# A change to a kernel

A Trainium2 kernel in raw Bass. Each change is traced through the code before it is run; then its result is given, and at the end why.

## The inputs

From the reference program:

~~~python
D_MODEL = 1024
BATCH = 1
SEQ = 512
DEPTH = 2
GRID_W = 64
CHUNK = 128
EPS = 1e-6
MIX_WIDTH = D_MODEL
RET_HEADS = 8
RET_DH = (MIX_WIDTH // 2) // RET_HEADS
RET_WIDTH = RET_HEADS * RET_DH
ROPE_BASE = 10000.0
NA_HEADS = 8
NA_DH = (MIX_WIDTH // 2) // NA_HEADS
NA_WIDTH = NA_HEADS * NA_DH
NA_WIN_R = 8
NA_WIN_C = 16
NA_QBLK = 16
AB_IN_DIM = 4 * RET_WIDTH + 3 * NA_WIDTH
SSD_INNER = 2 * D_MODEL
SSD_HEADDIM = 64
SSD_HEADS = SSD_INNER // SSD_HEADDIM
SSD_GROUPS = 4
SSD_HPG = SSD_HEADS // SSD_GROUPS
SSD_STATE = 128
SSD_CONV = 5
SSD_XBC = SSD_INNER + 2 * SSD_GROUPS * SSD_STATE
SSD_IN_DIM = SSD_INNER + SSD_XBC + 2 * SSD_HEADS
FFN_DIM = 2816
FFN_CONV = 3
N_EVEN = (DEPTH + 1) // 2
N_ODD = DEPTH // 2
CHUNK_2 = 64
N_MIXERS = 4
N_A = len(range(0, DEPTH, N_MIXERS))
N_B = len(range(1, DEPTH, N_MIXERS))
N_C = len(range(2, DEPTH, N_MIXERS))
N_D = len(range(3, DEPTH, N_MIXERS))
Q_BLOCK = 128
MLA_HEADS = 16
MLA_NOPE = 64
MLA_ROPE = 32
MLA_V = 64
def setup_inputs(seed=0):
    out = dict(first_inputs(seed))
    for name, value in second_inputs(seed + 1).items():
        if name != "x":
            out[name + "_2"] = value
    return out
def setup_inputs(seed=0):
    import zlib
    import numpy as np
    out = dict(_drawn_inputs(seed))
    spreads = {}
    factors = {'c_conv_b': 2.952,
     'norm_mix_2': 6.07,
     'norm_ffn_2': 3.682,
     'mla_q_norm_2': 8.0,
     'mla_kv_norm_2': 8.0,
     'mla_q_gain_2': 8.0,
     'mla_k_gain_2': 8.0,
     'mlstm_head_norm_2': 8.0}
    for name, (base, spread) in spreads.items():
        noise = np.random.default_rng([zlib.crc32(name.encode()), seed]).standard_normal(out[name].shape)
        drawn = base * np.exp(spread * noise) if base else spread * noise
        out[name] = __import__('jax').numpy.asarray(drawn.astype(out[name].dtype))
    for name, factor in factors.items():
        out[name] = (out[name] * factor).astype(out[name].dtype)
    return out
~~~

## The kernel

This version passes the check below. Parts that the changes do not touch are left out, as marked.

~~~python
import math
from contextlib import ExitStack
import numpy as np
import concourse.bass as bass
from concourse import mybir
F32 = mybir.dt.float32
F32R = mybir.dt.float32r
ALU = mybir.AluOpType
ACT = mybir.ActivationFunctionType
AX = mybir.AxisListType
P = 128
SEQ = 512
DM = 1024
KT = DM // P
# ... lines 15 to 17 left out
BLOCK = 8 * P
# ... lines 19 to 31 left out
NGATE = FGATE + ML_HEADS
# ... lines 33 to 35 left out
STREAM = [("ab_in", 28), ("ab_out", 8), ("up0", 44), ("down0", 22), ("c_in", 41), ("c_out", 16),
# ... lines 37 to 55 left out
TABLES = {"base": [("ident", P), ("ones", P)],
          "ab": [("blk64", P), ("rot", P), ("cos", SEQ), ("sin", SEQ), ("dist", WIDE - 1), ("namask", 3 * 256)],
# ... lines 58 to 61 left out
def shape_tables():
# ... lines 63 to 73 left out
    def angles(half, base_row, rows):
        inv = (f(1.0) / (f(10000.0) ** (np.arange(half, dtype=f) / f(half)))).astype(f)
        ang = np.arange(SEQ, dtype=f)[:, None] * inv[None, :]
        cos, sin = np.cos(ang).T.astype(f), np.sin(ang).T.astype(f)
        c, s = np.zeros((P, SEQ), f), np.zeros((P, SEQ), f)
        for r in range(rows):
            c[base_row + r], s[base_row + r] = cos[r % half], sin[r % half]
        return c, s
    cos, sin = angles(32, 0, P)
# ... lines 83 to 92 left out
    t = {"ident": np.eye(P), "ones": np.ones((P, P)),
         "blk64": (p // HD == np.arange(P)[None, :] // HD) / HD, "rot": rotation(32, P, 0),
         "cos": cos, "sin": sin, "dist": np.arange(WIDE - 1)[None, :] - 384 - p,
# ... lines 96 to 100 left out
    def __init__(self, base, r=None, step=4):
        self.base, self.r, self.step = base, r, step
# ... lines 103 to 108 left out
    def value(self, mult=1, plus=0):
        b = self.base * mult + plus
        return b if self.r is None else self.r * (self.step * mult) + b
def tiles(eng, lo, hi, group=4):
    trips = (hi - lo) // group
    if trips >= 2:
        with eng.Fori(0, trips) as r:
            for c in range(group):
                yield At(lo + c, r, group)
        lo += trips * group
    for m in range(lo, hi):
        yield At(m)
def build(nc, A, stop=None):
    with ExitStack() as ctx:
        sems = {}
        def sem(name):
            if name not in sems:
                sems[name] = ctx.enter_context(nc.semaphore(name))
            return sems[name]
# ... lines 128 to 130 left out
        def place(name, n, dt=F32, at=None):
            if at is None:
                at = top[0]
                top[0] += (n + 7) // 8 * 8
            assert at + n <= words, (name, at, n, words)
            return nc.alloc_sbuf_tensor_at(name, [P, n], dt, offset=base_byte + 4 * at), at
        xT, _ = place("xT", KT * SEQ)
# ... lines 138 to 140 left out
        hnhi, hn_at = place("hnhi", KT * SEQ, F32R)
        hnlo, _ = place("hnlo", KT * SEQ, F32R)
        ahi, a_at = place("ahi", 2 * SEQ, F32R)
        alo, _ = place("alo", 2 * SEQ, F32R)
        mT, m_at = place("mT", KT * SEQ)
# ... lines 146 to 152 left out
        over_hn, _ = place("over_hn", 2 * KT * SEQ, at=hn_at)
        cq_parts, _ = place("cq_parts", 6 * SEQ, F32R, at=m_at)
        over_a, _ = place("over_a", 4 * SEQ, at=a_at)
        ident, ones = base_t[:, 0:P], base_t[:, P:2 * P]
        bank = [ctx.enter_context(nc.psum_tensor(f"bank{i}", [P, SEQ], F32)) for i in range(8)]
        def tile(m, lo=0, hi=P):
            if isinstance(m, At):
                if m.r is None:
                    m = m.base
                else:
                    return arena[lo:hi, bass.ds(m.value(SEQ), SEQ)]
            return arena[lo:hi, m * SEQ:(m + 1) * SEQ]
# ... lines 165 to 172 left out
        def mt(m):
            return mT[:, m * SEQ:(m + 1) * SEQ]
        def table_map(kind, at):
            out = {}
            for n, w in TABLES[kind]:
                out[n] = at
                at += w
# ... lines 180 to 183 left out
        AB_T = table_map("ab", 28 * SEQ)
        NA_BIAS = 28 * SEQ + TABLE_WORDS["ab"]
# ... lines 186 to 189 left out
        def const(v, lo=0, hi=P):
# ... lines 191 to 199 left out
        act_order, dve_order = ordered("act_order"), ordered("dve_order")
# ... lines 201 to 205 left out
        def sp_stream(sp):
            sp_load(sp, At(2))
            sp_load(sp, At(3))
            for i in tiles(sp, 4, NBLOCKS):
# ... lines 210 to 220 left out
        def dve_split(dve, i):
            if i.base >= NBLOCKS:
                return
            slot, part = i.base % 4, i.base % 2
            dve.wait_ge(sem("w_hi"), i.value(1, 1))
            dve.tensor_tensor(wlo[:, part * BLOCK:(part + 1) * BLOCK], wraw[:, slot * BLOCK:(slot + 1) * BLOCK],
                              whi[:, part * BLOCK:(part + 1) * BLOCK], ALU.subtract).then_inc(sem("w_lo"), 1)
        def w_parts(i, c, n=P):
            at = (i.base % 2) * BLOCK + c
            return whi[:, at:at + n], wlo[:, at:at + n]
        def three(pe, out, w, a, start, stop):
            (wh, wl), (ah, al) = w, a
            pe.matmul(out, wh, ah, start=start, stop=False)
            pe.matmul(out, wh, al, start=False, stop=False)
            return pe.matmul(out, wl, ah, start=False, stop=stop)
        def hn_parts(k):
            return hnhi[:, k * SEQ:(k + 1) * SEQ], hnlo[:, k * SEQ:(k + 1) * SEQ]
        def act_exp_ln(act):
            act.preload_act_table_set("natural_log_exp_and_others")
        NORM_G = [("mix_pre", 0), ("ffn_pre", 0), ("mix_pre", 8), ("ffn_pre", 8),
                  ("mix2", 0), ("ffn2", 0), ("mix2", 8), ("ffn2", 8)]
        def act_rsqrt(act, src, dst, scale, eps, done, lo=0, hi=P):
            act_order(act, act.activation(dst, src, ACT.Ln, bias=const(eps, lo, hi), scale=scale))
            act.activation(dst, dst, ACT.Exp, scale=-0.5).then_inc(sem(done), 1)
        def act_norm(act, n):
            g, g0 = NORM_G[n]
            for m in range(KT):
                if n == 0:
                    if m == 0:
                        act.wait_ge(sem("cols_loaded"), 16)
                    if m % 4 == 0:
                        act.wait_ge(sem(f"x_loaded{m // 4}"), 16)
# ... lines 253 to 258 stand in the diff
            dve.wait_ge(sem("norm_hi"), 8 * n + m + 1)
            dve.scalar_tensor_tensor(out=hn_parts(m)[1], in0=xt(m), scalar=col(g, g0 + m), in1=hn_parts(m)[0],
                                     op0=ALU.mult, op1=ALU.subtract).then_inc(sem("hn_ready"), 1)
        def dve_norm_sum(dve, n):
            for m in range(1, KT):
                dve.wait_ge(sem("norm_sq"), 8 * n + m + 1)
                ins = dve.tensor_tensor(mt(0), mt(0), mt(m), ALU.add)
                if m < KT - 1:
                    dve_order(dve, ins)
                else:
                    ins.then_inc(sem("norm_added"), 1)
        def pe_norm_sum(pe, n):
            if n == 0:
                pe.wait_ge(sem("base_loaded"), 16)
            pe.wait_ge(sem("norm_added"), n + 1)
            pe.matmul(bank[4][:, :], ones, mt(0), start=True, stop=True).then_inc(sem("norm_sum"), 1)
        def act_norm_rstd(act, n):
            act.wait_ge(sem("norm_sum"), n + 1)
# ... lines 277 to 282 stand in the diff
            dve_norm_sum(dve, norm)
        def dve_scaled(dve, name, m, norm, out, done, scale=None, view=None, hi=P):
            wait_up(dve, name, m)
            if m.base == 0:
                dve.wait_ge(sem("norm_rstd"), norm + 1)
            src, by = bank[m.base % 4][0:hi, :], rstd[0:hi, :]
            if view:
                src, by = src.rearrange(view, r=ROWS), by.rearrange(view, r=ROWS)
            if scale is None:
                dve.tensor_tensor(out, src, by, ALU.mult).then_inc(sem(done), 1)
            else:
                dve.scalar_tensor_tensor(out=out, in0=src, scalar=scale, in1=by, op0=ALU.mult, op1=ALU.mult)\
                    .then_inc(sem(done), 1)
        def pe_up(pe, name, norm, segments, between=None):
            b0 = FIRST[name]
            for lo, hi, read, more in segments:
                for m in tiles(pe, lo, hi):
                    i = m + b0
                    pe.wait_ge(sem("w_lo"), i.value(1, 1))
                    if read:
                        pe.wait_ge(sem(read), m.value(1, more))
                    for k in range(KT):
                        if m.base == 0:
                            pe.wait_ge(sem("hn_ready"), 8 * norm + k + 1)
                        mm = three(pe, bank[m.base % 4][:, :], w_parts(i, k * P), hn_parts(k), k == 0, k == KT - 1)
                    mm.then_inc(sem("w_used"), 1)
                    if m.r is None and m.base == 1:
                        pe_norm_sum(pe, norm)
                    if between and m.r is None:
                        between(pe, m.base)
        def wait_up(eng, name, m):
            eng.wait_ge(sem("w_used"), m.value(1, FIRST[name] + 1))
        def act_high(act, name, k):
# ... lines 316 to 325 left out
        def act_down(act, name, K, begun):
# ... lines 327 to 329 left out
            for lo, hi in ((1, 4), (4, K - 1), (K - 1, K)):
                for k in tiles(act, lo, hi):
# ... lines 332 to 334 left out
        def dve_down(dve, name, K, begun):
# ... lines 336 to 338 left out
            for lo, hi in ((1, 4), (4, K - 1), (K - 1, K)):
                for k in tiles(dve, lo, hi):
# ... lines 341 to 343 left out
        def pe_down(pe, name, K, d, free):
            b0 = FIRST[name]
            for lo, hi in ((0, 1), (1, K - 1), (K - 1, K)):
                for k in tiles(pe, lo, hi):
# ... lines 348 to 351 left out
                    for m in (4, 5, 6, 7, 0, 1, 2, 3) if lo == 0 else range(KT):
                        if lo == 0:
                            free(pe, m)
                        mm = three(pe, bank[m][:, :], w_parts(k + b0, m * P), a, lo == 0, lo == K - 1)
                        if lo == K - 1:
                            mm.then_inc(sem("down_done" if m < KT - 1 else "w_used"), 1)
                    if lo < K - 1:
                        mm.then_inc(sem("w_used"), 1)
            if d < 4:
                pe_post(pe, d)
        def wait_down(eng, name, K, d, m):
            if m < KT - 1:
# ... lines 364 to 368 left out
        def act_post(act, name, K, d):
            for m in range(KT):
# ... lines 371 to 374 left out
        def pe_post(pe, d):
            pe.wait_ge(sem("post_added"), d + 1)
            for m in (0, KT - 2, KT - 1):
                pe.wait_ge(sem("post_sq"), 8 * d + m + 1)
                mm = pe.matmul(bank[0][:, :], ones, post_sq(m), start=m == 0, stop=m == KT - 1)
            mm.then_inc(sem("post_sum"), 1)
        def dve_post(dve, name, K, d, g, g0):
# ... lines 382 to 384 left out
            for m in range(1, KT - 2):
                dve.wait_ge(sem("post_sq"), 8 * d + m + 1)
                ins = dve.tensor_tensor(post_sq(0), post_sq(0), post_sq(m), ALU.add)
                if m < KT - 3:
                    dve_order(dve, ins)
# ... lines 390 to 392 left out
            for m in range(KT + 2):
                if m == 0:
                    dve.tensor_tensor(mt(0), mt(0), rstd[:, :], ALU.mult).then_inc(sem("post_unit"), 1)
                elif m < KT:
# ... lines 397 to 400 left out
        def pool_post(pool, d):
            for m in range(KT):
                pool.wait_ge(sem("post_unit"), 8 * d + m + 1)
                pool.tensor_tensor(xt(m), xt(m), mt(m), ALU.add).then_inc(sem("x_ready"), 1)
        def dve_add(dve, name, K, d):
            for m in range(KT + 1):
                if m < KT:
                    wait_down(dve, name, K, d, m)
                    dve.tensor_tensor(xt(m), xt(m), bank[m][:, :], ALU.add).then_inc(sem("x_ready"), 1)
# ... lines 410 to 418 left out
        def cbuf(m):
            c = (m.base % 4) * SEQ
            return mT[:, c:c + SEQ]
        def ubuf(m):
            c = (4 + m.base % 4) * SEQ
            return mT[:, c:c + SEQ]
        def act_ffn_up(act, f):
            b0 = FIRST[f"up{f}"]
            for lo, hi in ((0, 4), (4, 40), (40, 44)):
                for m in tiles(act, lo, hi):
# ... lines 429 to 441 left out
        def dve_ffn_up(dve, f):
            b0 = FIRST[f"up{f}"]
            for lo, hi in ((0, 4), (4, 40), (40, 44)):
                for m in tiles(dve, lo, hi):
# ... lines 446 to 455 left out
                    dve.scalar_tensor_tensor(out=c[:, 1:SEQ], in0=u[:, 0:SEQ - 1], scalar=col("fw", m + 132 * f),
                                             in1=c[:, 1:SEQ], op0=ALU.mult, op1=ALU.add).then_inc(sem("ffn_left"), 1)
                    dve.wait_ge(sem("ffn_left"), m.value(1, 44 * f + 1))
                    dve.scalar_tensor_tensor(out=c[:, 0:SEQ - 1], in0=u[:, 1:SEQ], scalar=col("fw", m + (132 * f + 88)),
                                             in1=c[:, 0:SEQ - 1], op0=ALU.mult, op1=ALU.add).then_inc(sem("ffn_conv"), 1)
# ... lines 461 to 465 left out
        def pe_ffn_up(pe, f, norm):
            pe_up(pe, f"up{f}", norm, [(0, 4, None, 0), (4, 44, "ffn_u", 44 * f - 3)])
        def act_mlp_up(act, f):
            b0 = FIRST[f"mlp_up{f}"]
            for lo, hi in ((0, 4), (4, MLP_TILES - 4), (MLP_TILES - 4, MLP_TILES)):
                for m in tiles(act, lo, hi):
# ... lines 472 to 478 left out
        def dve_mlp_up(dve, f):
            b0 = FIRST[f"mlp_up{f}"]
            for lo, hi in ((0, 4), (4, MLP_TILES - 4), (MLP_TILES - 4, MLP_TILES)):
                for m in tiles(dve, lo, hi):
# ... lines 483 to 492 left out
        def pe_mlp_up(pe, f, norm):
            pe_up(pe, f"mlp_up{f}", norm, [(0, 4, None, 0), (4, 32, "mlp_relu", 32 * f - 3)])
        def dve_softplus(dve, k, y, t, stages=(0, 1, 2, 3)):
# ... lines 496 to 499 left out
            if 1 in stages:
                dve.wait_ge(sem("sp_exp"), k + 1)
                dve.tensor_scalar(w, u, 1.0, None, ALU.add).then_inc(sem("sp_w"), 1)
                dve.wait_ge(sem("sp_w"), k + 1)
                dve_order(dve, dve.tensor_scalar(c, w, 1.0, None, ALU.subtract))
                dve_order(dve, dve.tensor_tensor(c, u, c, ALU.subtract))
            if 2 in stages:
                dve_order(dve, dve.reciprocal(r, w))
            if 3 in stages:
                dve_order(dve, dve.tensor_tensor(c, c, r, ALU.mult))
                dve.wait_ge(sem("sp_ln"), k + 1)
                dve_order(dve, dve.tensor_tensor(l, l, c, ALU.add))
                dve.scalar_tensor_tensor(out=y, in0=y, scalar=0.0, in1=l, op0=ALU.max, op1=ALU.add)\
# ... lines 513 to 522 left out
        def pe_softmax(pe, n0, items, probs, turned, first, before, hook):
# ... lines 524 to 530 left out
            def turn(n):
# ... lines 532 to 537 left out
                for c in range(0, w, P):
                    mm = pe.transpose(bank[2 + n % 2][:, c:c + P], probs(n)[:, c:c + P], ident)
                mm.then_inc(sem("item_transposed"), 1)
            def values(n):
# ... lines 542 to 544 left out
                for c, v in enumerate(it["v"]):
                    mm = pe.matmul(it["out"], v, turned(n)[:, c * P:(c + 1) * P], start=c == 0, stop=c == len(it["v"]) - 1)
                mm.then_inc(sem("item_valued"), 1)
# ... lines 548 to 575 left out
        def dve_softmax(dve, n0, items, biased, probs, stat, ready, hook):
            N = len(items)
            for n in range(N + 2):
                if n < N:
# ... lines 580 to 585 left out
                    dve_order(dve, dve.tensor_tensor_reduce(out=biased(n)[:, 0:w], in0=bank[n % 2][:, 0:w], in1=it["bias"],
                                                            scale=1.0, scalar=NEG, op0=ALU.add, op1=ALU.max,
                                                            accum_out=stat(2, n)))
                    dve.tensor_scalar(stat(0, n), stat(2, n), -1.0, None, ALU.mult).then_inc(sem("item_max"), 1)
                if n >= 2:
# ... lines 591 to 593 left out
                    dve_order(dve, dve.reciprocal(stat(3, m), stat(1, m)))
# ... lines 595 to 600 left out
        RV, RG, NQ, NK, NV = 8, 12, 16, 20, 24
        SHIFT = [0, 64, 128, 192, 256, 320, 384]
        KEY0 = [0, 64, 192, 256]
        vs_ret = over_hn[:, 0:4 * SEQ]
        vs_na = over_hn[:, 4 * SEQ:11 * SEQ]
        ab = {n: arena[:, a:a + w] for (n, w), a in zip(TABLES["ab"], [AB_T[n] for n, _ in TABLES["ab"]])}
        def ret_table(h):
            a = 11 * SEQ + (h % 2) * (WIDE - 1)
            return over_hn[:, a:a + WIDE - 1]
        ret_arg = mT[:, 0:WIDE - 1]
        def ret_probs(n):
            a = 1024 + (n % 3) * SEQ
            return mT[:, a:a + SEQ]
        def na_biased(n):
            return mT[:, (n % 2) * 256:(n % 2 + 1) * 256]
        def na_probs(n):
            a = 2560 + (n % 4) * 256
            return mT[:, a:a + 256]
        def na_turned(n):
            a = (3584 if n % 4 < 2 else 512) + (n % 2) * 256
            return mT[:, a:a + 256]
        def na_table(h, v, n=1):
            a = (h % 2) * 768 + v * 256
            return over_a[:, a:a + n * 256]
        def act_ab_up(act):
            for lo, hi in ((0, 4), (4, 12), (12, 16), (16, 28)):
                for m in tiles(act, lo, hi):
                    if m.base == 0:
                        act_first_split(act, "ab_in", 0)
                    act_split(act, m + (FIRST["ab_in"] + 2))
                    if lo == 12:
                        act.wait_ge(sem("ab_read"), m.value(1, 1))
# ... lines 633 to 639 stand in the diff
                    if lo < 16:
                        dve_scaled(dve, "ab_in", m, 0, tile(m), "ab_read")
# ... lines 642 to 683 stand in the diff
            def value(n):
                h, t = n // 4, n % 4
# ... lines 686 to 692 stand in the diff
                          ret_probs(n), start=t == 0, stop=t == 3).then_inc(sem("ret_valued"), 1)
            for n in range(33):
                if n < 32:
                    h, t = n // 4, n % 4
                    lo, hi = rows(h)
                    pe.wait_ge(sem("rot_done"), 4 + h // 2 + 1)
                    if n >= 2:
# ... lines 700 to 705 stand in the diff
            lg = cols[:, COL["lgam"]:COL["lgam"] + 16]
            dve.wait_ge(sem("cols_loaded"), 16)
            t = [over_a[:, i * 16:(i + 1) * 16] for i in range(5)]
            dve_order(dve, dve.tensor_scalar(lg, lg, -1.0, None, ALU.mult))
            dve_softplus(dve, 0, lg, t)
            def arg(h):
                if h >= 1:
                    dve.wait_ge(sem("ret_arg"), h)
                if h >= 2:
                    dve.wait_ge(sem("ret_probs"), 4 * (h - 1))
                dve_order(dve, dve.tensor_scalar(ret_arg, ab["dist"], col("lgam", 8 + h), -1.0, ALU.mult, ALU.mult))
                dve.scalar_tensor_tensor(out=ret_table(h), in0=ab["dist"], scalar=col("lgam", h), in1=ret_arg,
                                         op0=ALU.mult, op1=ALU.max).then_inc(sem("ret_arg"), 1)
            arg(0)
            for n in range(32):
                h, t = n // 4, n % 4
                if t == 1 and h < 7:
                    arg(h + 1)
                dve.wait_ge(sem("ret_table"), h + 1)
                dve.wait_ge(sem("ret_scored"), n + 1)
                if n >= 3:
                    dve.wait_ge(sem("ret_valued"), n - 2)
                dve.scalar_tensor_tensor(out=ret_probs(n), in0=bank[n % 2][:, :], scalar=HD ** -0.5,
                                         in1=ret_table(h)[:, 384 - t * P:896 - t * P], op0=ALU.mult, op1=ALU.mult)\
                    .then_inc(sem("ret_probs"), 1)
# ... lines 731 to 736 stand in the diff
                if h >= 1 and h % 2 == 0:
                    j = h // 2 - 1
                    act.wait_ge(sem("ret_valued"), 8 * (j + 1))
                    act.activation(tile(RV + j), bank[2 + j % 2][:, :], ACT.Copy).then_inc(sem("ret_out"), 1)
        def gn_pe(pe, n):
            j, s = divmod(n, 6)
            if j < 4 and s == 0:
                pe.wait_ge(sem("ret_out"), j + 1)
                pe.matmul(bank[4][:, :], ab["blk64"], tile(RV + j), start=True, stop=True).then_inc(sem("gn_mean"), 1)
            if j < 4 and s == 3:
                pe.wait_ge(sem("gn_sq"), j + 1)
                pe.matmul(bank[5][:, :], ab["blk64"], sq[:, 0:SEQ], start=True, stop=True).then_inc(sem("gn_var"), 1)
        def gn_dve(dve, n):
            j, s = divmod(n, 6)
            y = tile(RV + j) if j < 4 else None
            if j < 4 and s == 1:
                dve.wait_ge(sem("gn_mean"), j + 1)
                dve.tensor_tensor(y, y, bank[4][:, :], ALU.subtract).then_inc(sem("gn_centered"), 1)
            if j < 4 and s == 5:
                dve.wait_ge(sem("gn_rstd"), j + 1)
                dve.wait_ge(sem("ret_gate"), j + 1)
                dve_order(dve, dve.tensor_tensor(y, y, rstd[:, :], ALU.mult))
                dve.scalar_tensor_tensor(out=y, in0=y, scalar=col("gn_g", j), in1=tile(RG + j), op0=ALU.mult,
                                         op1=ALU.mult).then_inc(sem("gn_done"), 1)
        def gn_act(act, n):
            j, s = divmod(n, 6)
            if j < 4 and s == 2:
                act.wait_ge(sem("gn_centered"), j + 1)
                act.activation(sq[:, 0:SEQ], tile(RV + j), ACT.Square).then_inc(sem("gn_sq"), 1)
            if j < 4 and s == 4:
                act.wait_ge(sem("gn_var"), j + 1)
                if j:
                    act.wait_ge(sem("gn_done"), j)
                act_rsqrt(act, bank[5][:, :], rstd[:, :], 1.0, EPS, "gn_rstd")
        def na_free(n):
            h, b = divmod(n, 4)
            def free(pe):
                if h % 2 == 0 and b == 0 and h >= 4:
                    pe.wait_ge(sem("na_out"), h // 2 - 1)
            return free
        NA_ITEMS = []
        for n in range(32):
            h, b = divmod(n, 4)
            lo, hi = rows(h)
            NA_ITEMS.append({
                "w": 256, "q": tile(NQ + h // 2, lo, hi)[:, b * P:(b + 1) * P],
                "k": tile(NK + h // 2, lo, hi)[:, KEY0[b]:KEY0[b] + 256], "bias": na_table(h, (0, 1, 1, 2)[b]),
                "v": [vs_na[:, i * SEQ + h * HD:i * SEQ + (h + 1) * HD] for i in (SHIFT.index(KEY0[b]), SHIFT.index(KEY0[b] + P))],
                "out": bank[6 + h // 2 % 2][lo:hi, b * P:(b + 1) * P], "free": na_free(n)})
        def na_collect(act, n):
            if n % 8 == 7:
                j = n // 8
                act.wait_ge(sem("item_valued"), n + 1)
                act.activation(tile(NV + j).rearrange("p (r c) -> p c r", r=ROWS),
                               bank[6 + j % 2][:, :].rearrange("p (c r) -> p c r", r=ROWS), ACT.Copy)\
                    .then_inc(sem("na_out"), 1)
        def pool_na_tables(pool):
            pool.wait_ge(sem("tables_loaded"), 16)
            pool.wait_ge(sem("bias_loaded"), 16)
            pool.wait_ge(sem("sp_done"), 1)
            for h in range(8):
                if h >= 2:
                    pool.wait_ge(sem("item_max"), 4 * (h - 1))
                for v, shift in enumerate((16, 8, 0)):
                    a = NA_BIAS + h * RPB_READ + shift * 15
                    pool.tensor_tensor(wide(na_table(h, v), [8, SPAN], [1, ROWS]),
# ... lines 803 to 824 stand in the diff
            dve_softmax(dve, 0, NA_ITEMS, na_biased, na_probs, stat, ready, gn_dve)
        def ab_ready(eng, k):
            if k.base < 4:
                eng.wait_ge(sem("gn_done"), k.base + 1)
            else:
                eng.wait_ge(sem("na_out"), k.base - 3)
        def ab_src(k):
            return tile(RV + k.base) if k.base < 4 else tile(NV + k.base - 4)
        def ab_free(pe):
            pe.wait_ge(sem("gn_done"), 4)
            pe.wait_ge(sem("item_turned"), 32)
            pe.wait_ge(sem("na_out"), 4)
        XC, BM, CM = 16, 32, 36
        step_f = arena[:, SSD_T["stepF"]:SSD_T["stepF"] + WIDE]
        step_b = arena[:, SSD_T["stepB"]:SSD_T["stepB"] + WIDE]
        qkm = [mT[:, i * 640:(i + 1) * 640] for i in range(4)]
        SMALL = SSD_T["stepF"] + TABLE_WORDS["step"] + 1024
        dt_s, cs_s, la_s = (arena[:, SMALL + i * 256:SMALL + (i + 1) * 256] for i in range(3))
        ssd_dt, ssd_la, ssd_cs = (tile(28 + i, 0, 64) for i in range(3))
        ssd_tmp = [tile(31 + i, 0, 64) for i in range(5)]
        def ssd_exp(n):
            a = 8 * SEQ + (n % 2) * 640
            return over_hn[:, a:a + 640]
        def ssd_probs(n):
            a = 8 * SEQ + 1280 + (n % 2) * 640
            return over_hn[:, a:a + 640]
        def ssd_clamped(h):
            return mT[:, 3072:4096] if h % 2 else over_hn[:, 8 * SEQ + 2560:8 * SEQ + 2560 + 1024]
        def ssd_row(h, d=0, n=1):
            if h % 3 == 2:
                a = SSD_T["stepF"] + TABLE_WORDS["step"] + d * SEQ
                return arena[:, a:a + n * SEQ]
# ... lines 857 to 867 left out
        def pe_c_up(pe):
            def between(pe, m):
                pe_dt(pe, {4: 0, 5: 1, 7: 2}.get(m))
            pe_up(pe, "c_in", 2, [(0, 1, None, 0), (1, 4, None, 0), (4, 9, "c_read", -3)] + [(9, 17, "c_read", -3), (17, 21, "c_read", -3), (21, 41, "c_raw", -20)],
                  between)
        def act_c_up(act):
# ... lines 874 to 887 left out
            for m in tiles(act, 9, 17):
# ... lines 889 to 898 left out
            for lo, hi in C_PARTS[3:]:
                for m in tiles(act, lo, hi):
# ... lines 901 to 914 left out
        def pool_c_up(pool):
            for lo, hi in C_PARTS[3:]:
                for m in tiles(pool, lo, hi):
                    pool.wait_ge(sem("c_raw"), m.value(1, -16))
                    pool.tensor_tensor(ubuf(m), ubuf(m), rstd[:, :], ALU.mult).then_inc(sem("c_u"), 1)
        def dve_c_up(dve):
            b0 = FIRST["c_in"]
            def taps(m):
                c, u = cbuf(m), ubuf(m)
                dve.wait_ge(sem("c_center"), m.value(1, -16))
                for i, (tap, s) in enumerate(((1, -1), (0, -2), (3, 1), (4, 2))):
# ... lines 926 to 928 left out
                    dve.scalar_tensor_tensor(out=o, in0=a, scalar=col("cw", m + (24 * tap - 17)), in1=o, op0=ALU.mult,
                                             op1=ALU.add).then_inc(sem("c_conv" if i == 3 else "c_tap"), 1)
# ... lines 931 to 938 left out
            for m in tiles(dve, 9, 17):
                dve_split(dve, m + (b0 + 2))
                dve_scaled(dve, "c_in", m, 2, tile(m + -1), "c_read")
            for lo, hi in C_PARTS[3:]:
                for m in tiles(dve, lo, hi):
# ... lines 944 to 947 left out
        def dve_dt(dve, m):
            if m == 0:
                dve.wait_ge(sem("c_read"), 1)
                dve_order(dve, dve.tensor_scalar(ssd_dt, ssd_dt, col("dtb", 0, 0, 64), None, ALU.add))
# ... lines 952 to 973 left out
        def pe_dt(pe, stage):
            if stage == 0:
                pe.wait_ge(sem("la_done"), 1)
                for i, src in enumerate((ssd_dt, ssd_la)):
                    for t in range(NT):
                        mm = pe.transpose(bank[4 + i][:, t * 64:(t + 1) * 64], src[:, t * P:(t + 1) * P], ident[0:64, 0:64])
                    mm.then_inc(sem("dt_turned"), 1)
            if stage == 1:
                pe.wait_ge(sem("dt_s"), 2)
                pe.wait_ge(sem("tables_loaded"), 32)
                for d in range(2):
                    for t in range(NT):
                        a = 385 - d - t * P
                        mm = pe.matmul(bank[6][32 * d:32 * d + 32, :], la_s[:, t * 64 + 32 * d:t * 64 + 32 * d + 32],
                                       step_f[:, a:a + SEQ], start=t == 0, stop=t == NT - 1)
                mm.then_inc(sem("cs_banked"), 1)
            if stage == 2:
                pe.wait_ge(sem("cs_row"), 2)
                for t in range(NT):
                    mm = pe.transpose(bank[7][:, t * 64:(t + 1) * 64], ssd_cs[:, t * P:(t + 1) * P], ident[0:64, 0:64])
                mm.then_inc(sem("cs_banked"), 1)
        def pool_decays(pool):
# ... lines 996 to 1010 left out
            for h in range(SSD_HEADS):
# ... lines 1012 to 1016 left out
                pool.tensor_tensor(ssd_clamped(h).rearrange("p (d t j) -> p d t j", d=2, t=NT),
                                   ssd_row(h, 0, 2).rearrange("p (d t j) -> p d t j", d=2, t=NT),
                                   wide(cs_s[:, h:h + 1], [32, 2], [64, NT], [0, P]), ALU.add).then_inc(sem("ssd_raised"), 1)
# ... lines 1020 to 1027 left out
        def pe_ssd(pe):
# ... lines 1029 to 1046 left out
            def prepare(g, i):
# ... lines 1048 to 1058 left out
                for j in range(4):
                    mm = pe.transpose(bank[4 + n % 2][:, j * P:(j + 1) * P], tile(XC + 4 * g + j)[:, t * P:(t + 1) * P], ident)
                mm.then_inc(sem("ssd_xturned"), 1)
# ... lines 1062 to 1120 left out
        def dve_ssd(dve):
            def gate(j):
                y = tile(XC + j)
                dve.wait_ge(sem("ssd_valued"), 8 * (j + 1))
                dve.scalar_tensor_tensor(out=y, in0=y, scalar=col("dskip", j), in1=bank[6 + j % 2][:, :], op0=ALU.mult,
                                         op1=ALU.add).then_inc(sem("ssd_y"), 1)
# ... lines 1127 to 1180 left out
        vs_mla = mT
# ... lines 1182 to 1189 left out
        def krope(lo=R0, hi=R1):
# ... lines 1191 to 1193 left out
        def mla_rq(n, hi=MLA_QK):
# ... lines 1195 to 1252 left out
        def dve_rope_key(dve):
# ... lines 1254 to 1258 left out
            dve.wait_ge(sem("tables_loaded"), 48)
            dve_order(dve, dve.tensor_tensor(mla_tmp(0)[R0:R1, :], bank[6][R0:R1, :], mla["msin"][R0:R1, :], ALU.mult))
            dve_order(dve, dve.tensor_tensor(krope(), krope(), mla["mcos"][R0:R1, :], ALU.mult))
            dve.tensor_tensor(krope(), krope(), mla_tmp(0)[R0:R1, :], ALU.add).then_inc(sem("krope"), 1)
        def pe_mla_up(pe):
            def between(pe, m):
                if m == 4:
                    pe_latent_sums(pe, 0)
            pe_up(pe, "mla_d", 4, [(0, 4, None, 0), (4, 6, "mla_raw", -3)], between)
# ... lines 1268 to 1281 left out
        def pe_mla_proj(pe):
            def project(i):
# ... lines 1284 to 1290 left out
                for k in range(kt):
                    mm = three(pe, bank[i % 4][0:w, :], w_parts(At(b), c + k * w, w), latent_parts(k0 + k), k == 0, k == kt - 1)
                mm.then_inc(sem("w_used" if LAST[i] else "proj_done"), 1)
            def sums(i):
# ... lines 1295 to 1311 left out
                else:
# ... lines 1313 to 1318 left out
                    for t in range(NT):
                        mm = pe.transpose(bank[4 + j % 2][:, t * P:(t + 1) * P], mla_v(j)[:, t * P:(t + 1) * P], ident)
                    mm.then_inc(sem("mv_banked"), 1)
            for i in range(33):
                if i < 32:
                    project(i)
                if i == 0:
                    pe.wait_ge(sem("krope"), 2)
                    pe.wait_ge(sem("tables_loaded"), 48)
# ... lines 1328 to 1375 left out
        def dve_mla_proj(dve):
            for i in range(33):
# ... lines 1378 to 1382 left out
                if j < 16:
# ... lines 1384 to 1387 left out
                    dve_order(dve, dve.tensor_tensor(q, q, mla["mcos"][R0:R1, :], ALU.mult))
                    dve.wait_ge(sem("q_sin"), j + 1)
                    dve_order(dve, dve.tensor_tensor(q, q, mla_tmp(j)[R0:R1, :], ALU.add))
# ... lines 1391 to 1455 left out
        vs_ml = mT
# ... lines 1457 to 1471 left out
        def act_ml_up(act):
# ... lines 1473 to 1475 left out
            for lo, hi in ((1, 9), (9, 17), (17, 25)):
                if lo == 17:
                    act.preload_act_table(ACT.Sigmoid)
                for m in tiles(act, lo, hi) if lo > 1 else map(At, range(lo, hi)):
# ... lines 1480 to 1485 left out
        def pe_ml_up(pe):
            def between(pe, m):
                pe_ml_gates(pe, {5: 0, 6: 1, 8: 2}.get(m))
            pe_up(pe, "ml_in", 6, [(0, 1, None, 0), (1, 4, None, 0), (4, 9, "ml_read", -3), (9, 25, "ml_read", -3)], between)
        def dve_ml_up(dve):
# ... lines 1491 to 1496 left out
            for lo, hi in ((1, 9), (9, 25)):
                for m in tiles(dve, lo, hi) if lo > 1 else map(At, range(lo, hi)):
# ... lines 1499 to 1502 left out
        def dve_ml_gates(dve, m):
            if m == 1:
                dve.wait_ge(sem("ml_tanh"), 1)
                dve_order(dve, dve.tensor_scalar(ml_g, ml_g, GATE_CAP, None, ALU.mult))
                dve_order(dve, dve.tensor_scalar(ml_f, ml_g, -1.0, None, ALU.mult))
            if m <= 4:
                dve_softplus(dve, 2, ml_f, ml_tmp, (m - 1,))
        def dve_ml_weights(dve):
# ... lines 1511 to 1513 left out
            dve.tensor_tensor(w_s.rearrange("p (t g) -> p t g", t=NT), cv, gv, ALU.add).then_inc(sem("ml_w"), 1)
        def pe_ml_gates(pe, stage):
            if stage == 0:
                pe.wait_ge(sem("sp_done"), 3)
                for i, src in enumerate((ml_g, ml_f)):
                    for t in range(NT):
                        mm = pe.transpose(bank[4 + i][:, t * NGATE:(t + 1) * NGATE], src[:, t * P:(t + 1) * P],
                                          ident[0:NGATE, 0:NGATE])
                    mm.then_inc(sem("ml_turned"), 1)
            if stage == 1:
                pe.wait_ge(sem("ml_small"), 2)
                pe.wait_ge(sem("tables_loaded"), 64)
                for t in range(NT):
                    a = 385 - t * P
                    mm = pe.matmul(bank[6][0:NGATE, :], f_s[:, t * NGATE:(t + 1) * NGATE], step_f[:, a:a + SEQ],
                                   start=t == 0, stop=t == NT - 1)
                mm.then_inc(sem("ml_turned"), 1)
            if stage == 2:
                pe.wait_ge(sem("ml_c"), 1)
                for t in range(NT):
                    mm = pe.transpose(bank[7][:, t * NGATE:(t + 1) * NGATE], ml_c[:, t * P:(t + 1) * P], ident[0:NGATE, 0:NGATE])
                mm.then_inc(sem("ml_turned"), 1)
# ... lines 1536 to 1563 left out
        def pe_ml(pe):
            pe.wait_ge(sem("ml_read"), 25)
            for i in range(8):
# ... lines 1567 to 1569 left out
                for j in range(4):
                    mm = pe.transpose(bank[2 + i % 2][:, j * P:(j + 1) * P], tile(8 + 4 * half + j)[:, t * P:(t + 1) * P], ident)
                mm.then_inc(sem("ml_vbanked"), 1)
# ... lines 1573 to 1643 left out
        def dve_ml(dve):
# ... lines 1645 to 1651 left out
            def gate(h):
                dve.wait_ge(sem("ml_rstd"), h + 1)
                for i in range(2):
                    y = tile(8 + 2 * h + i)
                    dve_order(dve, dve.scalar_tensor_tensor(out=y, in0=y, scalar=col("hnorm", 2 * h + i), in1=ml_r(h),
# ... lines 1657 to 1659 left out
            def clamp(n):
# ... lines 1661 to 1663 left out
                dve.tensor_scalar(ml_clamped(n), bc_ml[:, h * SEQ + t * P:h * SEQ + (t + 1) * P],
                                  w_s[:, t * 4 + h:t * 4 + h + 1], CAP, ALU.add, ALU.min).then_inc(sem("ml_clamped"), 1)
# ... lines 1666 to 1669 left out
            for n in range(16):
# ... lines 1671 to 1673 left out
                dve.wait_ge(sem("tables_loaded"), 64)
# ... lines 1675 to 1741 left out
        def _(sp):
# ... lines 1743 to 1752 left out
            for m in range(KT):
                sp.wait_ge(sem("x_ready"), 56 + m + 1)
                sp.dma_start(A["out"][m * P:(m + 1) * P, :], xt(m)).then_inc(sem("out_stored"), 16)
            sp.wait_ge(sem("out_stored"), 16 * KT)
        @block.gpsimd
        def _(pool):
# ... lines 1759 to 1761 left out
            pool.dma_start(arena[:, AB_T["blk64"]:AB_T["blk64"] + TABLE_WORDS["ab"]], A["t_ab"])\
                .then_inc(sem("tables_loaded"), 16)
# ... lines 1764 to 1767 left out
            pool.dma_start(arena[:, SSD_T["stepF"]:SSD_T["stepF"] + TABLE_WORDS["step"]], A["t_step"])\
                .then_inc(sem("tables_loaded"), 16)
# ... lines 1770 to 1774 left out
            pool.dma_start(arena[:, MLA_T["mmask"]:MLA_T["mmask"] + TABLE_WORDS["mla"]], A["t_mla"])\
                .then_inc(sem("tables_loaded"), 16)
            pool.wait_ge(sem("x_ready"), 40)
            pool.dma_start(arena[:, ML_T["stepF"]:ML_T["stepF"] + TABLE_WORDS["step"]], A["t_step"])\
                .then_inc(sem("tables_loaded"), 16)
# ... lines 1780 to 1803 left out
            act_mlp_up(act, 0)
            act_out(act, "mlp_down0")
            act_ml_up(act)
            act_exp_ln(act)
            act_ml(act)
            act_out(act, "ml_out")
            act_mlp_up(act, 1)
            act_out(act, "mlp_down1")
        @block.vector
        def _(dve):
            dve_split(dve, At(0))
            for m in range(KT):
                dve_low(dve, 0, m)
            dve_ab_up(dve)
            dve_ab(dve)
            dve_out(dve, "ab_out")
            dve_ffn_up(dve, 0)
            dve_out(dve, "down0")
            dve_c_up(dve)
            dve_ssd(dve)
            dve_out(dve, "c_out")
            dve_ffn_up(dve, 1)
            dve_out(dve, "down1")
            dve_mla_up(dve)
            dve_mla(dve)
            dve_out(dve, "mla_o")
            dve_mlp_up(dve, 0)
            dve_out(dve, "mlp_down0")
            dve_ml_up(dve)
            dve_ml_weights(dve)
            dve_ml(dve)
            dve_out(dve, "ml_out")
            dve_mlp_up(dve, 1)
# ... lines 1837 to 1843 stand in the diff
            pe_out(pe, "down0")
            pe_c_up(pe)
            pe_ssd(pe)
            pe_out(pe, "c_out")
            pe_ffn_up(pe, 1, 3)
            pe_out(pe, "down1")
            pe_mla_up(pe)
            pe_mla(pe)
            pe_out(pe, "mla_o")
            pe_mlp_up(pe, 0, 5)
            pe_out(pe, "mlp_down0")
            pe_ml_up(pe)
            pe_ml(pe)
            pe_out(pe, "ml_out")
            pe_mlp_up(pe, 1, 7)
            pe_out(pe, "mlp_down1")
def lay_out(inp):
    def a(name):
        return np.asarray(inp[name])
    def up(w, order=None):
        n = w.shape[1] // P
        b = w.reshape(KT, P, n, P).transpose(2, 1, 0, 3)
        return (b if order is None else b[order]).reshape(n, P, BLOCK)
    def padded(w, first, total):
        out = np.zeros((w.shape[0], total), w.dtype)
        out[:, first:first + w.shape[1]] = w
        return out
    def down(w):
        return w.reshape(-1, P, BLOCK)
    pairs = np.arange(44).reshape(2, 22).T.reshape(-1)
    conv = list(range(16, 24)) + list(range(16))
    def heads(w, kt, per, width, count):
# ... lines 1876 to 1938 left out
~~~

## The check

Each version is built for the chip and then run in the instruction-level simulator with its race detector on. The run must end, and the outputs must be finite and agree with the reference within bounds. A version can fail by a data race, a semaphore race, a deadlock, NaN or inf, wrong values, a read of memory that it has not written, or a refusal by the build. The simulator fills memory that was never written with NaN and refuses most reads of bytes that still belong to an earlier tile. The race detector takes semaphore waits and drains, with what follows from them, as order. Queue order serves between TensorE's matmuls and transposes, except in the row-tile case below; on another engine it does not order a compute instruction's write after an earlier compute instruction's read, whatever the distance. It also counts as data races, when nothing orders them, two engines on one PSUM bank and 32-partition quadrant, reads included; two matmuls from different row tiles of one tiling mode into one bank and quadrant; and two Pool instructions in which different Q7 cores both read or both write the same 16 partitions, the cores being counted from each operand's start partition. A wait on an engine's compute instruction covers its earlier compute instructions. Most reads of SBUF or PSUM bytes last written under another tensor's name are refused, padding included.

## Change 1, to the kernel above

~~~diff
--- before.py
+++ after.py
@@ -253,6 +253,8 @@
                 else:
                     act.wait_ge(sem("x_ready"), 8 * (n - 1) + m + 1)
                 act.activation(hn_parts(m)[0], xt(m), ACT.Copy, scale=col(g, g0 + m)).then_inc(sem("norm_hi"), 1)
+        def act_norm_squares(act):
+            for m in range(KT):
                 act.activation(mt(m), xt(m), ACT.Square).then_inc(sem("norm_sq"), 1)
         def dve_low(dve, n, m):
             g, g0 = NORM_G[n]
@@ -277,6 +279,7 @@
             act_rsqrt(act, bank[4][:, :], rstd[:, :], 1.0 / DM, EPS, "norm_rstd")
         def act_first_split(act, name, norm):
             act_split(act, At(FIRST[name] + 1))
+            act_norm_squares(act)
             act_norm_rstd(act, norm)
         def dve_first_split(dve, name, norm):
             dve_split(dve, At(FIRST[name] + 1))
@@ -633,7 +636,7 @@
                         act.activation(tile(m), tile(m), ACT.Silu).then_inc(sem("ret_gate"), 1)
         def dve_ab_up(dve):
             for lo, hi in ((0, 4), (4, 16), (16, 20), (20, 28)):
-                for m in tiles(dve, lo, hi):
+                for m in tiles(dve, lo, hi) if lo < 20 else map(At, range(lo, hi)):
                     if m.base == 0:
                         dve_first_split(dve, "ab_in", 0)
                     dve_split(dve, m + (FIRST["ab_in"] + 2))
@@ -642,42 +645,44 @@
                     else:
                         dve_scaled(dve, "ab_in", m, 0, tile(m).rearrange("p (c r) -> p r c", r=ROWS), "ab_read",
                                    HD ** -0.5 if lo == 16 else None, "p (r c) -> p r c")
+                    if lo == 20:
+                        dve_rotary(dve, m.base - 20)
         def dve_splits(dve, name, n):
             for m in tiles(dve, 0, n):
                 dve_split(dve, m + (FIRST[name] + 1))
-        def pe_turn_values(pe):
-            pe.wait_ge(sem("ab_read"), 28)
-            for i in range(11):
-                if i >= 2:
-                    pe.wait_ge(sem("v_turned"), i - 1)
-                at = i * P if i < 4 else SHIFT[i - 4]
-                for j in range(4):
-                    mm = pe.transpose(bank[6 + i % 2][:, j * P:(j + 1) * P],
-                                      tile((RV if i < 4 else NV) + j)[:, at:at + P], ident)
-                mm.then_inc(sem("v_banked"), 1)
-        def act_turn_values(act):
-            for i in range(11):
+        def pe_turn_value(pe, i):
+            if i == 0:
+                pe.wait_ge(sem("ab_read"), 28)
+            if i >= 2:
+                pe.wait_ge(sem("v_turned"), i - 1)
+            at = i * P if i < 4 else SHIFT[i - 4]
+            for j in range(4):
+                mm = pe.transpose(bank[6 + i % 2][:, j * P:(j + 1) * P],
+                                  tile((RV if i < 4 else NV) + j)[:, at:at + P], ident)
+            mm.then_inc(sem("v_banked"), 1)
+        def act_turn_values(act, lo, hi):
+            for i in range(lo, hi):
                 act.wait_ge(sem("v_banked"), i + 1)
                 act.activation(over_hn[:, i * SEQ:(i + 1) * SEQ], bank[6 + i % 2][:, :], ACT.Copy)\
                     .then_inc(sem("v_turned"), 1)
-        def pe_rotary(pe):
-            pe.wait_ge(sem("tables_loaded"), 16)
-            pe.wait_ge(sem("ab_read"), 28)
-            for n in range(8):
-                if n >= 2:
-                    pe.wait_ge(sem("rot_sin"), n - 1)
-                pe.matmul(bank[4 + n % 2][:, :], ab["rot"], tile(n), start=True, stop=True).then_inc(sem("rot_turned"), 1)
-        def dve_rotary(dve):
-            dve.wait_ge(sem("tables_loaded"), 16)
-            for n in range(8):
-                t = mT[:, (2 + n % 2) * SEQ:(3 + n % 2) * SEQ]
-                dve.wait_ge(sem("rot_turned"), n + 1)
-                if n >= 2:
-                    dve.wait_ge(sem("rot_done"), n - 1)
-                dve.tensor_tensor(t, bank[4 + n % 2][:, :], ab["sin"], ALU.mult).then_inc(sem("rot_sin"), 1)
-                dve_order(dve, dve.tensor_tensor(tile(n), tile(n), ab["cos"], ALU.mult))
-                dve.wait_ge(sem("rot_sin"), n + 1)
-                dve.tensor_tensor(tile(n), tile(n), t, ALU.add).then_inc(sem("rot_done"), 1)
+        def pe_rotary(pe, n):
+            if n == 0:
+                pe.wait_ge(sem("tables_loaded"), 16)
+            else:
+                pe.wait_ge(sem("rot_done"), n)
+            pe.matmul(bank[4 + n % 2][:, :], ab["rot"], tile(n), start=True, stop=True).then_inc(sem("rot_turned"), 1)
+        def dve_rotary(dve, n):
+            if n == 0:
+                dve.wait_ge(sem("tables_loaded"), 16)
+                dve.wait_ge(sem("ab_read"), 8)
+            t = mT[:, (2 + n % 2) * SEQ:(3 + n % 2) * SEQ]
+            dve.wait_ge(sem("rot_turned"), n + 1)
+            if n >= 2:
+                dve.wait_ge(sem("rot_done"), n - 1)
+            dve.tensor_tensor(t, bank[4 + n % 2][:, :], ab["sin"], ALU.mult).then_inc(sem("rot_sin"), 1)
+            dve_order(dve, dve.tensor_tensor(tile(n), tile(n), ab["cos"], ALU.mult))
+            dve.wait_ge(sem("rot_sin"), n + 1)
+            dve.tensor_tensor(tile(n), tile(n), t, ALU.add).then_inc(sem("rot_done"), 1)
         def rows(h):
             return (h % 2) * HD, (h % 2) * HD + HD
         def pe_retention(pe):
@@ -686,7 +691,7 @@
                 lo, hi = rows(h)
                 pe.wait_ge(sem("ret_probs"), n + 1)
                 if n == 0:
-                    pe.wait_ge(sem("v_turned"), 11)
+                    pe.wait_ge(sem("v_turned"), 4)
                 if h % 2 == 0 and t == 0 and h >= 4:
                     pe.wait_ge(sem("ret_out"), h // 2 - 1)
                 pe.matmul(bank[2 + h // 2 % 2][lo:hi, :], vs_ret[:, t * SEQ + h * HD:t * SEQ + (h + 1) * HD],
@@ -700,6 +705,8 @@
                         pe.wait_ge(sem("ret_probs"), n - 1)
                     pe.matmul(bank[n % 2][:, :], tile(4 + h // 2, lo, hi)[:, t * P:(t + 1) * P], tile(h // 2, lo, hi),
                               start=True, stop=True).then_inc(sem("ret_scored"), 1)
+                for i in range(4 + 2 * n, min(6 + 2 * n, 11)):
+                    pe_turn_value(pe, i)
                 if n >= 1:
                     value(n - 1)
         def dve_retention(dve):
@@ -731,6 +738,8 @@
         def act_retention(act):
             act_softplus(act, 0, [over_a[:, i * 16:(i + 1) * 16] for i in range(5)])
             for h in range(9):
+                if h == 1:
+                    act_turn_values(act, 4, 11)
                 if h < 8:
                     act.wait_ge(sem("ret_arg"), h + 1)
                     act.activation(ret_table(h), ret_table(h), ACT.Exp, scale=-1.0).then_inc(sem("ret_table"), 1)
@@ -803,22 +812,28 @@
                                        wide(arena[:, a:a + 1], [15, SPAN], [1, ROWS]),
                                        wide(ab["namask"][:, v * 256:v * 256 + 1], [8, SPAN], [1, ROWS]), ALU.add)\
                         .then_inc(sem("na_table"), 1)
+        def pe_ab_up(pe):
+            def between(pe, m):
+                if m >= 20:
+                    pe_rotary(pe, m - 20)
+            pe_up(pe, "ab_in", 0, [(0, 4, None, 0), (4, 20, "ab_read", -3)] + [(m, m + 1, "ab_read", -3) for m in range(20, 28)],
+                  between)
         def pe_ab(pe):
-            pe_rotary(pe)
-            pe_turn_values(pe)
+            for i in range(4):
+                pe_turn_value(pe, i)
             pe_retention(pe)
             def first(pe):
                 pe.wait_ge(sem("ret_out"), 4)
             def before(pe, n):
                 if n < 2:
                     pe.wait_ge(sem("ret_probs"), 31 + n)
+                    pe.wait_ge(sem("v_turned"), 11)
             pe_softmax(pe, 0, NA_ITEMS, na_probs, na_turned, first, before, gn_pe)
         def act_ab(act):
-            act_turn_values(act)
+            act_turn_values(act, 0, 4)
             act_retention(act)
             act_softmax(act, 0, NA_ITEMS, na_biased, na_probs, na_turned, stat, na_collect, gn_act)
         def dve_ab(dve):
-            dve_rotary(dve)
             dve_retention(dve)
             def ready(dve, n):
                 dve.wait_ge(sem("na_table"), 3 * (n // 4) + 3)
@@ -1837,7 +1852,7 @@
             dve_out(dve, "mlp_down1")
         @block.tensor
         def _(pe):
-            pe_up(pe, "ab_in", 0, [(0, 4, None, 0), (4, 28, "ab_read", -3)])
+            pe_ab_up(pe)
             pe_ab(pe)
             pe_out(pe, "ab_out")
             pe_ffn_up(pe, 0, 1)
~~~

### Trace

1. Hunks in order.
 - act_norm loses its Square, which moves to a new `act_norm_squares` (mt(0..7), `norm_sq`).
 - `act_first_split` calls it between `act_split(FIRST+1)` and `act_norm_rstd`.
 - `dve_ab_up` unrolls tiles 20 to 27 and runs `dve_rotary(m-20)` after each.
 - `pe_turn_values` becomes `pe_turn_value(pe, i)` (banks 6, 7, `v_banked`), and `act_turn_values` takes a range.
 - `pe_rotary` and `dve_rotary` take one n (banks 4, 5, mT columns 2*SEQ to 4*SEQ, `rot_turned`, `rot_sin`, `rot_done`).
 - `value(0)` waits `v_turned` 4; turns 4 to 10 go inside `pe_retention`; Act does them at h == 1.
 - `pe_ab_up` splits the segments and passes `between`; `before` gains `v_turned` 11; the dve_rotary and pe_up calls are replaced.

2. Squares: does anything use mt(m) or xt(m) between the old place and the new one? In act_norm Act has waited `x_ready` up to 8*(n-1)+8 before act_first_split. Pool's `xt(m) += mt(m)` carries `x_ready`, so every pool read of mt is finished. For n = 0 the `x_loaded` waits come first. New writers of mT need `norm_rstd`, which needs `norm_sum`, `norm_added` and all eight `norm_sq`. The target value 8*n+m+1 stays right with one call per norm. Whether every stage reaches its statistics through act_first_split lies partly in lines left out; the printed ab_up does.

3. Can the squares block? PE tile 0 needs `hn_ready` and `w_lo`; `hn_ready` comes from dve_low after `norm_hi`, which stays in act_norm. DVE does `dve_split(FIRST+1)`, which waits `w_hi` from an act_split placed before the squares, then dve_norm_sum. PE waits `norm_added` only after tile 1, whose `w_lo` precedes dve_norm_sum. Act waits `norm_sum` after the squares. No cycle.

4. PE segments. `tiles(pe, 0, 4)` has one trip, so it is static; `(4, 20)` has four trips and is a Fori, so `between` is skipped there; each `(m, m+1)` is static, so between sees 20 to 27. For m = 0..3 the test `m >= 20` fails. pe_norm_sum still fires once, at base 1. `m.base == 0` occurs once. The waits `ab_read` at m-3 are unchanged: 17 at m = 20, so bank 0 was read for tile 16.

5. Rotary data. At n = 0 (m = 20) PE holds `ab_read` >= 17, so tiles 0 to 7 are written. Bank 4 held the norm sum; Act's Ln read it before `norm_rstd`, DVE waited that before its first `ab_read`, and PE has seen `ab_read`. For n >= 1 PE waits `rot_done` n, so the DVE read of bank 4 + n%2 by trip n-2 is complete. DVE overwrites tile(n) only after `rot_turned` n+1.

6. Rotary on DVE, where queue order does not cover a write after a read. Buffer t is mt(2) or mt(3); dve_norm_sum read them, and DVE later waited `norm_rstd`, which follows `norm_added`. Trip n >= 2 waits `rot_done` n-1, which covers the add of trip n-2. `dve.wait_ge(sem("ab_read"), 8)` covers the DVE's own writes of tiles 0 to 7. The multiply by cos is ordered and `rot_sin` n+1 is awaited before the add.

7. Rotary deadlock by hand. PE m = 20: w_lo 21 came from DVE trip 18; rotary 0 issues. PE m = 21: w_lo 22 from DVE trip 19; then it waits `rot_done` 1. DVE trip 20: split 22 needs Act's split 22, which can need only block 20 used (done); scaled 20 needs `w_used` 21 (done); rotary 0 needs `rot_turned` 1 (done). Middle trip m = 24: PE waits `rot_done` 4 after `w_used` 25; DVE trip 23 needs `w_used` 24 and `rot_turned` 4, both earlier. Last, m = 27: rotary 7 waits 7, from DVE trip 26. It holds. `tables_loaded` 16 is now needed earlier; pool's lines before that DMA are left out, and nothing printed ties it to the end of ab_up.

8. `ret_probs(0)` is mt(2), which trip 6 used, while PE scores wait only `rot_done` 5. Is DVE's add of trip 6 ordered before that write? Trip 7's dve_order and `rot_sin` 8 wait come after it, and a wait covers earlier instructions. Trip 7's add on mt(3) is covered by the ordered operations at the start of dve_retention. Closed.

9. DVE writes ret_table(0) at over_hn from 11*SEQ, the old hnlo. PE's last read there is tile 27, before rotary 7 on PE; DVE waited `rot_turned` 8. Good.

10. Turns. In pe_ab i = 0 waits `ab_read` 28, which also frees banks 0 to 3 for scores and retention outputs. Turns 2 and 3 wait `v_turned` 1 and 2. In pe_retention n = 0 gives 4, 5; n = 1 gives 6, 7; n = 2 gives 8, 9; n = 3 gives 10; n >= 4 gives an empty range. The eleven turns are complete, and each waits `v_turned` i-1, so Act's read of i-2 in the same bank is over.

11. Turn deadlock: PE n = 1 at i = 6 needs `v_turned` 5, made by Act at h == 1, after softplus, `ret_arg` 1 and ret_table(0). DVE's arg(0) depends on softplus only. While Act sits in turns 4 to 10, PE needs `ret_probs` 1 (n = 2) and 2 (n = 3), value(2) needs 3; all use ret_table(0), with h = 0. DVE n = 1 runs arg(1) waiting only `ret_arg` 1. DVE n = 3 needs `ret_valued` 1, from value(0), which needs `v_turned` 4. PE reaches turn 10 without ret_table(1). Act then proceeds. No cycle.

12. Overwrites: Act's `ret_out` writes RV + j after `ret_valued` 8, behind turns 0 to 3 on PE. NV tiles are overwritten after `item_valued`, behind turn 10. vs_na ends at 11*SEQ, where ret_table begins, so the late turns do not meet DVE's table writes. Old hn bytes there were last read by PE before `v_banked` 1.

13. Banks 6 and 7 and vs_na in the softmax: `pe.wait_ge(sem("v_turned"), 11)` for n < 2 precedes their use if `before` runs ahead of the first values; its call site is left out, though its existing `ret_probs` waits suit the first items. The `gn_mean` and `gn_var` statistics in banks 4, 5 follow `rot_done` 8 on PE at h = 6.

14. Operands: fp32 matmuls and transposes into PSUM, Act copies to SBUF, no new kind. `v_turned` is raised by Act alone, in order, and `rot_done` by DVE alone, so no wait has competing increments.

15. No fault was found. The riskiest new access is the reuse of banks 6 and 7 and vs_na after the delayed turns, closed by the wait on `v_turned` 11 in `before`; next is the rotary PE/DVE handshake, closed by `rot_done` n. What remains is in unseen lines. The forecast is that the version should pass.

Verdict before the run: it passes the check (chance of passing: 88 in 100).

### Result

The version passed the check.

## Why change 1 passed

A near version deadlocked:

~~~text
DeadlockException: Deadlock detected!
simulate(): machine quiescent with 34 timeline(s) still parked — deadlock:
  core 0 I-15895: parked on SemWait { wait: SyncWait { sync_type: semaphore, id: 108, ant_name: Some("w_lo"), wait_mode: sem_ge_reg, wait_value: None, wait_reg: Some("SP_tmp_105") }, receive_overhead_ns: 0 }
  core 0 I-163: parked on SemWait { wait: SyncWait { sync_type: semaphore, id: 117, ant_name: Some("item_max"), wait_mode: sem_ge_imm, wait_value: Some(4), wait_reg: None }, receive_overhead_ns: 35 }
[cut]
~~~

From that version to this one:

~~~diff
--- before.py
+++ after.py
@@ -706,6 +706,6 @@
                     pe.matmul(bank[n % 2][:, :], tile(4 + h // 2, lo, hi)[:, t * P:(t + 1) * P], tile(h // 2, lo, hi),
                               start=True, stop=True).then_inc(sem("ret_scored"), 1)
-                if n < 7:
-                    pe_turn_value(pe, 4 + n)
+                for i in range(4 + 2 * n, min(6 + 2 * n, 11)):
+                    pe_turn_value(pe, i)
                 if n >= 1:
                     value(n - 1)
~~~

The fragile point is the loop Act → PE → DVE → Act. At `h == 1` Act runs `act_turn_values(act, 4, 11)` before it makes table 1, so `ret_table` stays at 1 until `v_banked` reaches 11. On PE, `for i in range(4 + 2 * n, min(6 + 2 * n, 11))` issues turns 4–5, 6–7, 8–9 and 10 at n = 0, 1, 2, 3. Turn 10 is therefore queued before `value(2)`. Everything PE waits for up to there is at most `ret_probs` 2, made with table 0, and `v_turned` 9, which Act supplies during the same turns.

The near version issued one turn per n, so turn 10 came at n = 6. At n = 5 PE reaches `value(4)`, which waits `ret_probs` 5. That needs DVE trip 4 (h = 1), which waits `ret_table` 2. Act cannot make it, since it waits `v_banked` 11 from the turn queued behind `value(4)`.

The printed part of the message names `item_max` 4, the wait that `pool_na_tables` makes at h = 2, and an SP wait on `w_lo`. Both would starve downstream of such a stall. The three waits of the loop are not in the printed part, so this link is likely, though the code alone gives the cycle. The rule is plain queue order on each engine, read from the code.

The trace in hindsight. Step 11 decided it: it walks Act through turns 4 to 10 and finds that "PE reaches turn 10 without ret_table(1)", which is the property the near version lacked. Step 10's count of turns per n recounts correctly.

Step 15 ranks banks 6 and 7 and vs_na as riskiest, while the nearest break was the turn pace of step 11. Steps 2, 7 and 13 leaned on left-out lines: other callers of the squares, the body of `act_split`, and where `before` is called. The pass settles these for the simulator; a chip was not run.

To carry over. When transposes are interleaved into a loop whose consumer engine drains them all before making the next table, check that the last one is queued ahead of the first wait that needs that table.
